# A change to a kernel

A Trainium2 kernel in Tile. Each change is traced through the code before it is run; then its result is given, and at the end why.

## The inputs

From the reference program:

~~~python
D_MODEL = 1024
BATCH = 1
SEQ = 512
DEPTH = 1
N_HEADS = 8
HEAD_DIM = 64
N_KV = 2
GQA = N_HEADS // N_KV
CMP_BLOCK = 32
CMP_STRIDE = 16
SLC_BLOCK = 64
N_SLC = 16
WINDOW = 512
Q_BLOCK = 128
SLC_Q_BLOCK = 64
FORCE_SCORE = 1e4
SCALE = 1.0 / math.sqrt(HEAD_DIM)
CONV_WIDTH = D_MODEL
CONV_K = 3
D_FF = 4 * D_MODEL
EPS = 1e-6
NEG_INF = -1e30
QW = N_HEADS * HEAD_DIM
KVW = N_KV * HEAD_DIM
SPLITS = (QW, KVW, KVW, KVW, KVW, KVW, KVW, 3 * N_HEADS,
          CONV_WIDTH, CONV_WIDTH, CONV_WIDTH, D_MODEL, D_MODEL)
PROJ_WIDTH = sum(SPLITS)
SPLIT_POINTS = tuple(int(v) for v in np.cumsum(SPLITS)[:-1])
kernel_name = "hybrid_nsa_shortconv_gated_block"
_drawn_inputs = setup_inputs
def setup_inputs(seed: int = 0) -> dict:
    key = jax.random.key(seed)
    ks = jax.random.split(key, 16)
    nrm = jax.random.normal
    L = DEPTH
    return {
        "x": nrm(ks[0], (BATCH, SEQ, D_MODEL), jnp.float32),
        "norm1_g": 1.0 + 0.1 * nrm(ks[1], (L, D_MODEL), jnp.float32),
        "w_in": nrm(ks[2], (L, D_MODEL, PROJ_WIDTH), jnp.float32) * D_MODEL ** -0.5,
        "q_norm_g": 1.0 + 0.1 * nrm(ks[3], (L, HEAD_DIM), jnp.float32),
        "k_norm_g": 1.0 + 0.1 * nrm(ks[4], (L, 3, HEAD_DIM), jnp.float32),
        "cmp_pos_k": 0.1 * nrm(ks[5], (L, CMP_BLOCK, HEAD_DIM), jnp.float32),
        "cmp_pos_v": 0.1 * nrm(ks[6], (L, CMP_BLOCK, HEAD_DIM), jnp.float32),
        "w_cmp_k": nrm(ks[7], (L, CMP_BLOCK * HEAD_DIM, HEAD_DIM), jnp.float32) * (CMP_BLOCK * HEAD_DIM) ** -0.5,
        "w_cmp_v": nrm(ks[8], (L, CMP_BLOCK * HEAD_DIM, HEAD_DIM), jnp.float32) * (CMP_BLOCK * HEAD_DIM) ** -0.5,
        "conv_w": nrm(ks[9], (L, CONV_K, CONV_WIDTH), jnp.float32) * CONV_K ** -0.5,
        "w_branch_a": nrm(ks[10], (L, QW, D_MODEL), jnp.float32) * QW ** -0.5,
        "w_branch_b": nrm(ks[11], (L, CONV_WIDTH, D_MODEL), jnp.float32) * CONV_WIDTH ** -0.5,
        "w_out": nrm(ks[12], (L, D_MODEL, D_MODEL), jnp.float32) * D_MODEL ** -0.5,
        "norm2_g": 1.0 + 0.1 * nrm(ks[13], (L, D_MODEL), jnp.float32),
        "w_up": nrm(ks[14], (L, D_MODEL, D_FF), jnp.float32) * D_MODEL ** -0.5,
        "w_down": nrm(ks[15], (L, D_FF, D_MODEL), jnp.float32) * D_FF ** -0.5,
    }
def setup_inputs(seed=0):
    import zlib
    import numpy as np
    out = dict(_drawn_inputs(seed))
    spreads = {}
    factors = {'q_norm_g': 3.747, 'k_norm_g': 4.887, 'cmp_pos_k': 8.0}
    for name, (base, spread) in spreads.items():
        noise = np.random.default_rng([zlib.crc32(name.encode()), seed]).standard_normal(out[name].shape)
        drawn = base * np.exp(spread * noise) if base else spread * noise
        out[name] = __import__('jax').numpy.asarray(drawn.astype(out[name].dtype))
    for name, factor in factors.items():
        out[name] = (out[name] * factor).astype(out[name].dtype)
    return out
~~~

## The kernel

This version passes the check below. Parts that the changes do not touch are left out, as marked.

~~~python
from contextlib import ExitStack
import concourse.bass as bass
import concourse.tile as tile
from concourse import mybir
F32 = mybir.dt.float32
F32R = mybir.dt.float32r
AF = mybir.ActivationFunctionType
ALU = mybir.AluOpType
AX = mybir.AxisListType
PSUM = bass.MemoryType.PSUM
P = 128
S = 512
DM = 1024
NH = 8
HD = 64
NT = S // P
NKO = DM // P
NFF = 4 * DM // P
EPS = 1e-6
NEG = -1.0e30
WMAX = 1024
Q0, KC0, VC0, KS0, VS0, KW0, VW0, G0 = 0, 512, 640, 768, 896, 1024, 1152, 1280
CB0, CC0, CX0, GA0, GB0 = 1304, 2328, 3352, 4376, 5400
C_POSK, C_POSV, C_GQ, C_GK, C_CW = 0, 16, 32, 33, 36
C_QS, C_SL, C_DD, C_DR, C_DC, C_MK, C_ID = 60, 68, 76, 588, 1100, 1228, 1356
C_G1 = C_ID + P
C_ALL = C_G1 + NKO
class Weights:
    def __init__(self, nc, raw, hl, flat, plan):
        self.nc, self.raw, self.hl, self.flat = nc, raw, hl, flat
        self.plan = plan
        self.at = 0
        self.loaded = {}
        self.parts = {}
        self.nl = 0
        self.wide = 1 << 30
        self.home = {}
        self.depth = 2
        self.step = 0
        self.ns = 0
    def dram(self, n):
        src = self.flat[self.at : self.at + P * n].rearrange("(p n) -> p n", p=P)
        self.at += P * n
        return src
    def load_to(self, i):
        while self.nl <= min(i, len(self.plan) - 1):
            e = self.plan[self.nl]
            n = e.shape[1]
            t = self.raw.tile([P, WMAX], F32, name="w_raw", tag="w_raw")
            for v in [slice(0, 512), slice(512, n)] if self.nl == 0 else [slice(0, n)]:
                self.nc.sync.dma_start(t[:, v], e[:, v])
            self.loaded[self.nl] = t[:, :n]
            self.nl += 1
    def split_step(self):
        nc, k = self.nc, self.ns
        if k >= len(self.plan):
            return
        if self.step == 0:
            self.load_to(k)
            pool = self.home.get(k, self.hl)
            hi = pool.tile([P, WMAX], F32R, name="w_hi", tag="w_hi")
            lo = pool.tile([P, WMAX], F32R, name="w_lo", tag="w_lo")
            self.parts[k] = (hi, lo)
        hi, lo = self.parts[k]
        t = self.loaded[k]
        n = t.shape[1]
        if k >= self.wide:
            v = slice(0, n)
        else:
            v = slice(0, n // 2) if self.step < 2 else slice(n // 2, n)
        if self.step % 2 == 0:
            nc.scalar.activation(hi[:, v], t[:, v], AF.Copy)
        else:
            nc.vector.tensor_tensor(lo[:, v], t[:, v], hi[:, v].bitcast(F32), ALU.subtract)
        self.step = (self.step + 1) % (2 if k >= self.wide else 4)
        if self.step == 0:
            self.loaded.pop(k)
            self.ns += 1
            self.load_to(self.ns + self.depth)
    def split_to(self, i):
        while self.ns <= min(i, len(self.plan) - 1):
            self.split_step()
    def get(self, i):
        self.split_to(i)
        return self.parts[i]
def layer(tc, flat, sizes, x, cst, wck, wcv, g2, out):
    nc = tc.nc
    top = ExitStack()
    def pool(name, bufs=1, psum=False, side=None, dram=False):
        kw = dict(name=name, bufs=bufs, reuse_waits="tile")
        if psum:
            kw["space"] = PSUM
        if dram:
            kw["space"] = bass.MemoryType.DRAM
        if side:
            kw["side"] = side
        es = ExitStack()
        p = es.enter_context(tc.tile_pool(**kw))
        return p, es.close
# ... lines 100 to 104 left out
    qkv, close_qkv = pool("qkv")
    sp, close_sp = pool("sp", side="right")
    pre, close_pre = pool("pre")
    ps_t, close_ps_t = pool("ps_t", 2, psum=True, side="left")
    ps_tr, close_ps_tr = pool("ps_tr", 2, psum=True, side="left")
    ps_acc, close_ps_acc = pool("ps_acc0", 4, psum=True, side="left")
    W = Weights(nc, wraw, whl, flat, [])
    W.plan = [W.dram(n) for n in sizes]
    dr, close_dr = pool("dr", dram=True)
    sums = []
    W.wide = len(W.plan)
    for g in range(4):
        for what in ("u", "d"):
            b11, b12, b21, b22 = (W.dram(2048) for _ in range(4))
            t1, t2, t3, t4 = t = [
                dr.tile([P, 2048], F32, name=f"t{what}{k + 1}_{g}") for k in range(4)
            ]
            sums.append([[m[:, v : v + 1024] for m in (b11, b12, b22, b21, *t)]
                         for v in (0, 1024)])
            def half(c, *ms):
                return [m[:, c * 1024 : (c + 1) * 1024] for m in ms]
            if what == "d":
                for m in (b11, b21, t1, t2, b22, t3, t4):
                    W.plan += half(0, m) + half(1, m)
            elif g:
                for c in range(2):
                    W.plan += half(c, b11, t1, t2, b22, t3, b21, t4)
            else:
                W.plan += half(0, b11, b21) + half(1, b11, b21) + half(0, t1) + half(1, t1) + half(0, t2, b22, t3)
                W.plan += half(1, t2) + half(0, t4) + half(1, t3, b22, t4)
    xs = [sp.tile([P, DM], F32, name=f"x{c}") for c in range(NT)]
    busy = sp.tile([P, 256], mybir.dt.int32, name="busy")
    nc.gpsimd.iota(busy, [[17749, 256]], base=1065353216, channel_multiplier=7001)
    busy = busy.bitcast(F32)
    cs = qkv.tile([P, C_ID], F32, name="cs")
    q_ss = qkv.tile([P, NT, NH], F32, name="q_ss")
    k_ss = qkv.tile([P, NT, 4], F32, name="k_ss")
    gq8 = qkv.tile([P, NH], F32, name="gq8")
    cst_s = qkv.tile([P, NT, NH], F32, name="cst_s")
    nst = qkv.tile([P, 4, 2, NT], F32, name="nst")
    qkv.tile([P, 56], F32, name="even")
    ident_g1 = cp.tile([P, P + NKO], F32, name="ident_g1")
    ident, g1t = ident_g1[:, :P], ident_g1[:, P:]
    warm_eps = cp.tile([P, 2], F32, name="warm_eps")
    warm, eps = warm_eps[:, 0:1], warm_eps[:, 1:2]
    nc.vector.memset(warm, 1.0)
    nc.vector.memset(eps, EPS)
    nc.scalar.activation(warm, warm, AF.Sqrt)
    def load_x(c):
        nc.sync.dma_start(xs[c], x[c * P : (c + 1) * P, :])
    nc.sync.dma_start(xs[0][:, :512], x[0:P, :512])
    nc.scalar.dma_start(ident_g1, cst[:, C_ID:])
    W.load_to(1)
    load_x(1)
    nc.sync.dma_start(xs[0][:, 512:], x[0:P, 512:])
    W.load_to(3)
    wck_t = pre.tile([P, 16, HD], F32, name="wck_t")
    wcv_t = pre.tile([P, 16, HD], F32, name="wcv_t")
    junk = sp.tile([P, DM], F32, name="junk")
    tx = sp.tile([P, DM], F32, name="tx")
    st1 = cp.tile([P, NT], F32, name="st1")
    xh = xtp.tile([P, NKO, S], F32R, name="xh")
    xl = xtp.tile([P, NKO, S], F32R, name="xl")
    def rms_scale(dst, ss, n):
        nc.scalar.activation(dst, ss, AF.Sqrt, scale=1.0 / n, bias=eps[: dst.shape[0]])
        nc.vector.reciprocal(dst, dst)
    idle = ps_acc.tile([P, 512], F32, name="acc", tag="acc")
    for _ in range(3):
        nc.tensor.matmul(idle[:, :256], busy[:, :P], busy, start=True, stop=True)
    g1p = [ps_t.tile([P, 512], F32, name="g1p", tag="acc") for _ in range(2)]
    for ko in range(NKO):
        o = ko % 4 * P
        nc.tensor.transpose(
            g1p[ko // 4][:, o : o + P], g1t[:, ko : ko + 1].to_broadcast([P, P]), ident
        )
    def norm_half(c, b):
        v = slice(b * 512, b * 512 + 512)
        nc.vector.scalar_tensor_tensor(
            xs[c][:, v], xs[c][:, v], st1[:, c : c + 1], g1p[b], op0=ALU.mult, op1=ALU.mult
        )
    def square(c):
        nc.scalar.activation(junk, xs[c], AF.Square, accum_out=st1[:, c : c + 1])
    def scale_rows(c):
        for b in range(2):
            norm_half(c, b)
    first = [ps_acc.tile([P, 4, P], F32, name="acc", tag="acc") for _ in range(2)]
    def first_square(b, ss):
        v = slice(b * 512, b * 512 + 512)
        nc.scalar.activation(junk[:, v], xs[0][:, v], AF.Square, accum_out=ss)
    def first_rows(b):
        v = slice(b * 512, b * 512 + 512)
        nc.vector.tensor_tensor(xs[0][:, v], xs[0][:, v], g1p[b], ALU.mult)
        for k in range(4):
            ko = 4 * b + k
            nc.tensor.transpose(first[b][:, k, :], xs[0][:, ko * P : (ko + 1) * P], ident)
    def part(c, b, src):
        return xh[:, 4 * b : 4 * b + 4, c * P : (c + 1) * P], xl[:, 4 * b : 4 * b + 4, c * P : (c + 1) * P], src[b]
    def high(c, b, src):
        h, _, m = part(c, b, src)
        nc.scalar.activation(h, m, AF.Copy)
    def low(c, b, src):
        h, l, m = part(c, b, src)
        nc.vector.tensor_tensor(l, m, h.bitcast(F32), ALU.subtract)
    def parts(c, src):
        for b in range(2):
            high(c, b, src)
            low(c, b, src)
    def blocks(m):
        return [m[:, b * 512 : b * 512 + 512].rearrange("p (k t) -> p k t", t=P) for b in range(2)]
    def transposed(src):
        pts = []
        for b in range(2):
            pt = ps_tr.tile([P, 4, P], F32, name="ptr", tag="tr")
            for k in range(4):
                ko = 4 * b + k
                nc.tensor.transpose(pt[:, k, :], src[:, ko * P : (ko + 1) * P], ident)
            pts.append(pt)
        return pts
    def scale_blocks(c, dst, src):
        row = busy[:, c * P : (c + 1) * P].unsqueeze(1).to_broadcast([P, 4, P])
        for d, m in zip(dst, src):
            nc.vector.tensor_tensor(d, m, row, ALU.mult)
    def mm3(ps, a, b, start, stop, **kw):
        nc.tensor.matmul(ps, a[0], b[0], start=start, stop=False, **kw)
        nc.tensor.matmul(ps, a[0], b[1], start=False, stop=False, **kw)
        nc.tensor.matmul(ps, a[1], b[0], start=False, stop=stop, **kw)
    q_sb = pre.tile([P, NT, 512], F32, name="q_sb")
    sq = pre.tile([P, 512], F32, name="sq")
    first_square(0, st1[:, 0:1])
    first_rows(0)
    W.split_step()
    high(0, 0, first)
    W.split_step()
    low(0, 0, first)
    W.split_to(0)
    load_x(2)
    load_x(3)
    nc.sync.dma_start(cs, cst[:, :C_ID])
    nc.sync.dma_start(wck_t, wck.rearrange("p (l e) -> p l e", e=HD))
    nc.sync.dma_start(wcv_t, wcv.rearrange("p (l e) -> p l e", e=HD))
    W.split_step()
    W.split_step()
    for b in range(2):
        v = slice(b * 512, b * 512 + 512)
        nc.vector.tensor_tensor(tx[:, v], xs[1][:, v], g1p[b], ALU.mult)
    W.split_to(1)
    first_square(1, warm)
    nc.gpsimd.tensor_tensor(st1[:, 0:1], st1[:, 0:1], warm, ALU.add)
    def xpart(ko, c):
        t = slice(c * P, (c + 1) * P)
        return xh[:, ko, t], xl[:, ko, t]
    q_ps = {}
    def q_product(c, ko, order=((0, 0), (0, 1), (1, 0))):
        if c not in q_ps:
            q_ps[c] = ps_acc.tile([P, 512], F32, name="acc", tag="acc")
        hl = W.get(ko // 2)
        w = slice(ko % 2 * 512, ko % 2 * 512 + 512)
        x2 = xpart(ko, c)
        for i, j in order:
            nc.tensor.matmul(
                q_ps[c], x2[i], hl[j][:, w],
                start=ko == 0 and (i, j) == (0, 0), stop=ko == NKO - 1 and (i, j) == order[-1],
            )
    late = ((0, 0), (1, 0), (0, 1))
    def q_products(c, kp):
        for ko in (2 * kp, 2 * kp + 1):
            q_product(c, ko)
    def q_finish(c):
        ps = q_ps[c]
        r = 1.0 if c > 1 else st1[:, c : c + 1]
        nc.scalar.activation(q_sb[:, c, :], ps, AF.Copy, scale=r)
        nc.scalar.activation(sq, ps, AF.Square, scale=r)
        nc.vector.tensor_reduce(
            q_ss[:, c, :], sq.rearrange("p (h d) -> p h d", d=HD), AX.X, ALU.add
        )
    q_product(0, 0)
    q_product(0, 1, late)
    q_product(0, 2, late)
    q_product(0, 3, late[:2])
    second = transposed(tx)
    q_product(0, 3, late[2:])
    high(1, 0, second)
    low(1, 0, second)
    high(1, 1, second)
    q_products(1, 0)
    first_rows(1)
    W.split_to(2)
    high(0, 1, first)
    low(0, 1, first)
    low(1, 1, second)
    q_products(1, 1)
    W.split_to(3)
    q_products(0, 2)
    square(1)
    square(2)
    rms_scale(st1[:, 0:3], st1[:, 0:3], DM)
    scale_rows(2)
    for dst, src in zip(blocks(tx), second):
        nc.scalar.activation(dst, src, AF.Copy)
    q_products(1, 2)
    pt = ps_tr.tile([P, 4, P], F32, name="ptr", tag="tr")
    for c in range(2):
        nc.tensor.transpose(pt[:, c, :], st1[:, c : c + 1].to_broadcast([P, P]), ident)
    nc.scalar.activation(busy, pt[:, 0:2, :].rearrange("p c t -> p (c t)"), AF.Copy)
    scale_blocks(0, blocks(xs[0]), first)
    square(3)
    rms_scale(st1[:, 3:4], st1[:, 3:4], DM)
    q_products(0, 3)
    parts(2, transposed(xs[2]))
    scale_rows(3)
    q_finish(0)
    q_products(1, 3)
    q_finish(1)
    q_products(2, 0)
    parts(0, blocks(xs[0]))
    q_products(2, 1)
    parts(3, transposed(xs[3]))
    scale_blocks(1, blocks(tx), blocks(tx))
    parts(1, blocks(tx))
    for c, kp in ((2, 2), (2, 3), (3, 0), (3, 1), (3, 2), (3, 3)):
        q_products(c, kp)
        if c == 3 and kp < 3:
            W.split_to(4 + kp)
        if kp == 3:
            q_finish(c)
    rms_scale(q_ss, q_ss, HD)
    for c in range(NT):
        v = q_sb[:, c, :].rearrange("p (h d) -> p h d", d=HD)
        (nc.gpsimd if c % 2 else nc.vector).tensor_tensor(
            v, v, q_ss[:, c, :].unsqueeze(2).to_broadcast([P, NH, HD]), ALU.mult
        )
    close_sp()
    W.depth = 4
    zp, close_zp = pool("zp", side="right")
    cvp, close_cvp = pool("cvp", 2, side="right")
    def sums_late(u):
        for (k, m), (k2, m2) in zip(((4, 0), (6, 1), (5, 2), (7, 3)), ((4, 1), (6, 2), (5, 4), (7, 5))):
            for h in u:
                nc.scalar.dma_start(h[k], h[m])
                nc.gpsimd.dma_start(h[k2], h[m2], accum_op=ALU.add)
                yield
    def sums_by_dma(sets):
        for u in sets:
            for k, m in ((4, 0), (6, 1), (5, 2), (7, 3)):
                for h in u:
                    nc.sync.dma_start(h[k], h[m])
                    yield
            for k, m in ((4, 1), (6, 2), (5, 4), (7, 5)):
                for h in u:
                    nc.gpsimd.dma_start(h[k], h[m], accum_op=ALU.add)
                    yield
    def sums_by_dve(sets, bufs):
        jobs = [h for u in sets for h in u] + [None]
        move = nc.sync.dma_start
        def add(a, b):
            nc.vector.tensor_tensor(a, a, b, ALU.add)
# ... lines 361 to 376 left out
    def background(steps, pace):
        for _ in bg[0]:
            pass
        bg[:] = steps, pace, 0.0
    def tick(us):
        bg[2] += us
        while bg[2] >= bg[1]:
            bg[2] -= bg[1]
            next(bg[0], None)
# ... lines 386 to 389 left out
    def later(k, fn):
        due.append((pos[0] + k, fn))
    def slot(us=None):
        pos[0] += 1
        tick(each[0] if us is None else us)
        for d in [d for d in due if d[0] <= pos[0]]:
            due.remove(d)
            d[1]()
        if items and items[0][0] <= pos[0]:
            items.pop(0)[1]()
    def drain():
        while items or due:
            slot(0)
    def tile_t(ci, rhs, nko, psp, tag="acc"):
        ps = psp.tile([P, S], F32, name="acc", tag=tag)
        tile_t_into(ps, ci, rhs, nko)
        return ps
    def tile_t_into(ps, ci, rhs, nko, n0=0, n1=S, ahead=2):
        hi, lo = W.get(ci)
        for ko in range(nko):
            w = slice(ko * P, (ko + 1) * P)
            mm3(
                ps[:, n0:n1],
# ... lines 413 to 417 left out
            if W.ns <= ci + ahead and ko % 2 == 0:
                W.split_step()
            slot()
        W.split_to(ci + ahead)
    KAB = {}
    for nm in ("ka", "kb", "va", "vb"):
        KAB[nm] = pre.tile([P, 8, 2, 32], F32, name=nm)
        if nm[1] == "b":
            nc.gpsimd.memset(KAB[nm][:, :, :, 31:32], 0.0)
    def cmp_rows(ps, nm, cpos):
        k = 0
        for half, ab in enumerate("ab"):
            dst = KAB[nm + ab]
            n = 32 - half
            for g in range(2):
                for par in range(2):
                    o = slice(par * HD, (par + 1) * HD)
                    src = ps[g * HD : (g + 1) * HD, :].rearrange(
                        "d (c l two) -> d two l c", two=2, l=8
# ... lines 437 to 446 left out
    kn = pre.tile([P, NT, 4, 2, HD], F32, name="kn")
    gates = cp.tile([P, NT, 24], F32, name="gates")
    V = qkv.tile([P, NT, 4, 2, HD], F32R, name="V")
    KS1 = [qkv.tile([P, 2 * S], F32R, name=f"KS1_{i}") for i in range(2)]
    KS2 = [qkv.tile([P, 2 * S], F32R, name=f"KS2_{i}") for i in range(2)]
    QS = [qkv.tile([P, S], F32R, name=f"QS_{h}") for h in range(NH)]
    nc.vector.tensor_scalar(
        gq8, cs[:, C_QS : C_QS + NH], cs[:, C_GQ : C_GQ + 1], None, op0=ALU.mult
    )
    def q_item(hp):
        pt = ps_tr.tile([P, 4, P], F32, name="ptr", tag="tr")
        for c in range(NT):
            nc.tensor.transpose(pt[:, c, :], q_sb[:, c, hp * P : (hp + 1) * P], ident)
        flat_pt = pt.rearrange("p c t -> p (c t)")
        both = []
        for e in range(2):
            h = 2 * hp + e
            a, b = slice(e * HD, (e + 1) * HD), slice((1 - e) * HD, (2 - e) * HD)
            both.append((h, a, b, gq8[a, h : h + 1]))
        for h, a, _, sc in both:
            nc.scalar.activation(QS[h][a, :], flat_pt[a, :], AF.Copy, scale=sc)
        for h, a, b, sc in both:
            nc.vector.scalar_tensor_tensor(
                QS[h][b, :], flat_pt[a, :], sc, QS[h][a, :].bitcast(F32),
                op0=ALU.mult, op1=ALU.subtract,
            )
    def k_item(i):
        br, g = i // 2, i % 2
        pt = ps_tr.tile([P, 4, P], F32, name="ptr", tag="tr")
        for c in range(NT):
            nc.tensor.transpose(
                pt[:, c if br else NT - 1 - c, :],
                kn[:, c, i, :, :].rearrange("p a d -> p (a d)"),
                ident,
            )
        flat_pt = pt.rearrange("p c t -> p (c t)")
# ... lines 483 to 485 left out
        nc.vector.scalar_tensor_tensor(
            k2, flat_pt, sc, k1.bitcast(F32), op0=ALU.mult, op1=ALU.subtract
        )
    kcn = pre.tile([64, 2, HD], F32, name="kcn")
    vcn = pre.tile([64, 2, HD], F32R, name="vcn")
    kc_ss = pre.tile([64, 1], F32, name="kc_ss")
    KC = qkv.tile([P, 2, 2, 32], F32R, name="KC")
    VC = qkv.tile([P, 2, 2, HD], F32R, name="VC")
    nc.gpsimd.memset(VC.bitcast(F32), 0.0)
    def compress(ps, nm, w):
        for l in range(16):
            src = KAB[nm + "ab"[l // 8]][:, l % 8, :, :].rearrange("p g c -> p (g c)")
            nc.tensor.matmul(ps, src, w[:, l, :], start=(l == 0), stop=(l == 15))
    def cmp_k():
        ps = ps_tr.tile([P, S], F32, name="ptr", tag="tr")
        compress(ps[:64, :HD], "k", wck_t)
        nc.scalar.activation(kcn[:, 0, :], ps[:64, :HD], AF.Square, accum_out=kc_ss)
        rms_scale(kc_ss, kc_ss, HD)
        for a in range(2):
            nc.vector.tensor_scalar(kcn[:, a, :], ps[:64, :HD], kc_ss, None, op0=ALU.mult)
    def cmp_v():
        ps = ps_tr.tile([P, S], F32, name="ptr", tag="tr")
        compress(ps[:64, :HD], "v", wcv_t)
        nc.scalar.activation(vcn[:, 0, :], ps[:64, :HD], AF.Copy)
        nc.vector.tensor_tensor(
            vcn[:, 1, :], ps[:64, :HD], vcn[:, 0, :].bitcast(F32), ALU.subtract
        )
        for g in range(2):
            src = vcn[32 * g : 32 * g + 32, :, :].bitcast(F32)
            nc.scalar.activation(VC[32 * g : 32 * g + 32, g, :, :], src, AF.Copy)
            nc.vector.tensor_copy(VC[64 + 32 * g : 96 + 32 * g, g, 0, :], src[:, 0, :])
    def cmp_kt():
        pt = ps_tr.tile([P, 4, P], F32, name="ptr", tag="tr")
        nc.tensor.transpose(pt[:, 0, :64], kcn.rearrange("p a d -> p (a d)"), ident[:64, :64])
        sc = cs[:, C_GK : C_GK + 1]
        src = pt[:, 0, :64].rearrange("p (g c) -> p g c", g=2)
        nc.scalar.activation(KC[:, :, 0, :], src, AF.Copy, scale=sc)
        nc.vector.scalar_tensor_tensor(
            KC[:, :, 1, :], src, sc, KC[:, :, 0, :].bitcast(F32), op0=ALU.mult, op1=ALU.subtract
        )
    def kv_gemm(ci):
        acc = [ps_acc.tile([P, 512], F32, name="acc", tag="acc") for _ in range(NT)]
        for kp in range(4):
            hi, lo = W.get(ci + kp)
            W.split_to(ci + kp + 2)
            for k in range(2):
                ko = 2 * kp + k
                w = slice(k * 268, (k + 1) * 268)
                for c in range(NT):
                    mm3(acc[c][:, :268], xpart(ko, c), (hi[:, w], lo[:, w]), ko == 0, ko == NKO - 1)
                slot(1.45)
        return acc
# ... lines 538 to 544 left out
    for c in range(NT):
        kraw = acc[c][:, :256].rearrange("p (b d) -> p b d", d=HD)
        nc.scalar.activation(sq[:, :256], acc[c][:, :256], AF.Square)
        nc.scalar.activation(kn[:, c, :, 0, :], kraw, AF.Copy)
        nc.scalar.activation(gates[:, c, 0:12], acc[c][:, 256:268], AF.Copy)
# ... lines 550 to 553 left out
    for c in range(NT):
        r = k_ss[:, c, :].unsqueeze(2).to_broadcast([P, 4, HD])
        nc.vector.tensor_tensor(kn[:, c, :, 1, :], kn[:, c, :, 0, :], r, ALU.mult)
        nc.gpsimd.tensor_tensor(kn[:, c, :, 0, :], kn[:, c, :, 0, :], r, ALU.mult)
    ps = tile_t(ci, (xh, xl), NKO, ps_t)
    ci += 1
# ... lines 560 to 581 left out
    pcs = [ap.tile([P, NH, 32], F32, name=f"pc{c}") for c in range(NT)]
    pct = [ap.tile([P, S], F32R, name=f"pct{r}") for r in range(4)]
    pbuf = [
        [ap.tile([P, P * (c + 1)], F32, name=f"p{b}_{c}") for c in range(1, NT)] for b in range(2)
    ]
    p0buf = [ap.tile([P, P], F32, name=f"pz{b}") for b in range(4)]
    def p_of(u, c):
        return pbuf[u % 2][c - 1] if c else p0buf[u % 4]
    ptb = [[ap.tile([P, 1408], F32R, name=f"pt{b}{i}") for i in range(2)] for b in range(2)]
    for t in ptb[0] + ptb[1]:
        nc.gpsimd.memset(t[:, 0:P].bitcast(F32), 0.0)
    nc.scalar.activation(gates, gates, AF.Exp, scale=-1.0)
    nc.vector.tensor_scalar(gates, gates, 1.0, None, op0=ALU.add)
    def cmp_scores(c):
        t = slice(c * P, (c + 1) * P)
        ps = ps_sc.tile([P, NH, 2, 32], F32, name="scc", tag="sc")
        for h in range(NH):
            g = h // 4
            nc.tensor.matmul(
                ps[:, 2 * (h % 4) + g, :, :], QS[h][:, t], KC[:, g, :, :].rearrange("p a c -> p (a c)"),
                start=True, stop=True,
# ... lines 603 to 611 left out
        nc.vector.tensor_reduce(s, pc, AX.X, ALU.max)
        nc.gpsimd.tensor_tensor(pc, pc, sb, ALU.subtract)
        nc.gpsimd.tensor_tensor(pc, pc, sl, ALU.mult)
        def second():
            nc.scalar.activation(pc, pc, AF.Exp)
            nc.gpsimd.tensor_tensor(pc, pc, mk, ALU.mult)
        def third():
            nc.vector.tensor_reduce(s, pc, AX.X, ALU.add)
            s_ = s.rearrange("p (r g) -> p r g", g=2)
            gt = gates[:, c, 0:NH].rearrange("p (g r) -> p r g", g=2)
            nc.vector.scalar_tensor_tensor(s_, s_, 1.0e-30, gt, op0=ALU.max, op1=ALU.mult)
            nc.vector.reciprocal(s, s)
            nc.gpsimd.tensor_tensor(pc, pc, sb, ALU.mult)
        later(3, second)
        later(6, third)
    def cmp_pt(k):
        pt = ps_tr.tile([P, 4, P], F32, name="ptr", tag="tr")
        for c in range(NT):
            nc.tensor.transpose(
                pt[:, c, :],
                pcs[c][:, 4 * k : 4 * k + 4, :].rearrange("p r c -> p (r c)"),
                ident,
            )
        flat_pt = pt.rearrange("p c t -> p (c t)")
        both = [(flat_pt[64 * i : 64 * i + 64], pct[2 * k + i]) for i in range(2)]
        for src, to in both:
            nc.scalar.activation(to[:64], src, AF.Copy)
        for src, to in both:
            nc.vector.tensor_tensor(to[64:], src, to[:64].bitcast(F32), ALU.subtract)
    units = [(h, br) for h in range(NH) for br in range(2)]
    oT = zp.tile([P, 4, S], F32, name="oT")
    pv_now = [None]
    def u_scores(u, c):
        h, br = units[u]
        n = P * (c + 1)
        a, b = (S - n, S + P) if c == 0 else (S, S + n) if br else (S - n, S)
        t = slice(c * P, (c + 1) * P)
        ps = ps_sc.tile([P, S], F32, name="sc", tag="sc")
        for k, ks in enumerate((KS1, KS2)):
            nc.tensor.matmul(
                ps[:, : b - a], QS[h][:, t], ks[h // 4][:, a:b], start=k == 0, stop=k == 1
            )
        def soft(v, src):
            p = p_of(v, c)
            mn, sm = (nst[:, v % 4, k, c : c + 1] for k in range(2))
            dd = C_DD + S - n if c == 0 or units[v][1] else C_DR
            nc.vector.tensor_tensor_reduce(
                p, src, cs[:, dd : dd + n], -(2.0 ** -(h + 1)), 3.0e38,
                op0=ALU.add, op1=ALU.min, accum_out=mn,
            )
            later(1, lambda: nc.scalar.activation(
                p, p, AF.Exp, scale=-1.0, bias=mn, accum_out=sm
            ))
        if c == 0:
            for k in range(2):
                soft(u + k, ps[:, k * P : (k + 1) * P])
        else:
            soft(u, ps[:, :n])
        def norm(c0):
            r = nst[:, u % 4, 1, c0 : c0 + 2]
            nc.vector.scalar_tensor_tensor(
                r, r, 1.0e-30, gates[:, c0 : c0 + 2, (br + 1) * NH + h], op0=ALU.max, op1=ALU.mult
            )
            nc.vector.reciprocal(r, r)
            for k in (c0 + 1, c0):
                nc.gpsimd.tensor_scalar(
                    p_of(u, k), p_of(u, k), nst[:, u % 4, 1, k : k + 1], 1.0,
                    op0=ALU.mult, op1=ALU.mult,
                )
        if c == 2 or c == br:
            later(3, lambda: norm(2 if c == 2 else 0))
    PT_AT = {3: 128, 2: 256, 1: 512, 0: 896}
    def u_trans(u, grp):
        br = units[u][1]
        pth, ptl = ptb[u % 2]
        pt = ps_tr.tile([P, S], F32, name="ptu", tag="tr")
        n = 0
        for j in grp:
            for c in range(j, NT):
                k = j if br else c - j
                nc.tensor.transpose(
                    pt[:, n : n + P], p_of(u, c)[:, k * P : (k + 1) * P], ident
                )
                n += P
        at = slice(PT_AT[grp[0]], PT_AT[grp[0]] + n)
        nc.scalar.activation(pth[:, at], pt[:, :n], AF.Copy)
        later(1, lambda: nc.vector.tensor_tensor(
            ptl[:, at], pt[:, :n], pth[:, at].bitcast(F32), ALU.subtract
        ))
    def u_pv(u, js):
# ... lines 702 to 704 left out
        if br == 0 and js[0] == 0:
            pv_now[0] = ps_pv.tile([P, S], F32, name="pv", tag="pv")
        pv = pv_now[0]
        for j in js:
            at, q0 = (0, 256) if j == 3 else (PT_AT[j], j * P)
            w = S - q0
            v = V[:, j, br * 2 + g, :, :].rearrange("p a d -> p (a d)")
            nc.tensor.matmul(
                pv[:, q0:], v, pth[:, at : at + w], start=(br == 0 and j == 0), stop=False
            )
            nc.tensor.matmul(
                pv[:HD, q0:], v[:, :HD], ptl[:, at : at + w], start=False, stop=False
            )
    def u_fin(u):
        h = units[u][0]
        g, r = h // 4, h % 4
        pv = pv_now[0]
        v = VC[:, g, :, :].rearrange("p a d -> p (a d)")
        nc.tensor.matmul(pv, v, pct[r], start=False, stop=True)
        o = oT[(h % 2) * HD : (h % 2 + 1) * HD, h // 2, :]
        nc.scalar.activation(o, pv[HD:, :], AF.Copy)
        nc.vector.tensor_tensor(o, pv[:HD, :], o, ALU.add)
    nu = len(units)
    seq, ends = [], []
    CMP_AT = [(0, 1), (0, 3), (1, 3), (2, 3)]
    for u in range(nu + 2):
        s = [lambda c=c, u=u: u_scores(u, c) for c in (3, 2, 1, 0)[: 4 - u % 2]] if u < nu else []
        t, f = [], []
        if 1 <= u <= nu:
# ... lines 734 to 749 left out
    def together(fs):
        return lambda: [f() for f in fs]
# ... lines 752 to 758 left out
    z = zp.tile([P, NKO, S], F32, name="z")
    us = [cvp.tile([P, S + 2], F32, name=f"u{b}", bufs=1) for b in range(2)]
    for u in us:
        nc.gpsimd.memset(u[:, 0:2], 0.0)
    for j in range(NKO):
        u = us[j % 2]
        cw = [cs[:, C_CW + 3 * j + k : C_CW + 3 * j + k + 1] for k in range(3)]
        y = cvp.tile([P, S], F32, name="y", tag="y", bufs=1)
# ... lines 767 to 769 left out
        def conv_u(u=u, y=y, ps=ps_x, cw=cw):
            nc.vector.tensor_tensor(u[:, 2:], ps, y, ALU.mult)
            nc.gpsimd.tensor_scalar(y, u[:, 2:], cw[2], 1.0, op0=ALU.mult, op1=ALU.mult)
        def conv_y(k, u=u, y=y, cw=cw):
            nc.vector.scalar_tensor_tensor(
                y, u[:, k : k + S], cw[k], y, op0=ALU.mult, op1=ALU.add
            )
        later(1, conv_u)
        later(4, lambda f=conv_y: f(1))
        later(6, lambda f=conv_y: f(0))
        ps_b = tile_t(ci + 2, (xh, xl), NKO, ps_t)
        later(1, lambda j=j, y=y, ps=ps_b: nc.vector.tensor_tensor(z[:, j, :], ps, y, ALU.mult))
        ci += 3
    drain()
# ... lines 784 to 787 left out
    zh = bp.tile([P, NKO, S], F32R, name="zh")
    zl = bp.tile([P, NKO, S], F32R, name="zl")
    oh = bp.tile([P, 4, S], F32R, name="oh")
    ol = bp.tile([P, 4, S], F32R, name="ol")
    mp, close_mp = pool("mp", side="right")
    mh = mp.tile([P, NKO, S], F32R, name="mh")
    ml = mp.tile([P, NKO, S], F32R, name="ml")
    mp.tile([P, 88], F32, name="even")
    bgp, close_bgp = pool("bgp", side="right")
    gp, close_gp = pool("gp", 2)
    def split(hi, lo, src):
        nc.scalar.activation(hi, src, AF.Copy)
        nc.vector.tensor_tensor(lo, src, hi.bitcast(F32), ALU.subtract)
    for n in range(NKO):
        sg = []
        for i in range(2):
            ps = tile_t(ci, (xh, xl), NKO, ps_t)
            s = gp.tile([P, S], F32, name=f"sg{i}", tag=f"sg{i}")
# ... lines 806 to 814 left out
        ps = tile_t(ci, (oh, ol), 4, ps_t)
        nc.vector.tensor_tensor(sg[0], ps, sg[0], ALU.mult)
        ps = tile_t(ci + 1, (zh, zl), NKO, ps_t)
        nc.vector.tensor_tensor(sg[1], ps, sg[1], ALU.mult)
        nc.vector.tensor_tensor(sg[0], sg[0], sg[1], ALU.add)
        split(mh[:, n, :], ml[:, n, :], sg[0])
        ci += 2
        if n == 0:
            r = [t[:, k : k + 2, :].rearrange("p a t -> p (a t)") for t, k in
                 ((z, 0), (z, 2), (z, 4), (z, 6), (oT, 0), (oT, 2))]
            r += [bgp.tile([P, 1024], F32, name=f"bg{k}") for k in range(2)]
# ... lines 826 to 829 left out
    NP = 4
    hp_, close_hp = pool("hp")
    hp_.tile([P, 8], F32, name="apart")
    hA = [hp_.tile([P, 3, 4, 256], F32R, name=f"hA{i}") for i in range(2)]
    hp_.tile([P, 120], F32, name="even")
    x1 = [hp_.tile([P, DM], F32, name=f"x1_{c}") for c in range(NT)]
    np_, close_np = pool("np")
    ht = np_.tile([P, 4, 4, 256], F32, name="ht")
    g2b = np_.tile([P, DM], F32, name="g2b")
    hn = [np_.tile([P, DM], F32, name=f"hn{b}") for b in range(2)]
    wo, close_wo = pool("wo", 2)
    W.home = {ci + 6: wo, ci + 7: wo}
    st2 = cp.tile([P, NT, 2], F32, name="st2")
# ... lines 843 to 846 left out
    def part(t, ko, c):
        s = slice(c * P, (c + 1) * P)
        return t[0][:, ko, s], t[1][:, ko, s]
    def res_add(c, nh, ps, o=0, n=512):
        v = x1[c][:, nh * 512 + o : nh * 512 + o + n]
        nc.vector.tensor_tensor(v, ps, v, ALU.add)
        return v
    def tok_gemm(ci, act, after, tok_outer, mid=None):
        if not tok_outer:
            acc = [ps_acc.tile([P, 512], F32, name="acc", tag="acc") for _ in range(NT)]
            for kp in range(4):
                hi, lo = W.get(ci + kp)
                W.split_to(ci + kp + 2)
                for k in range(2):
                    ko = 2 * kp + k
                    w = slice(k * 512, (k + 1) * 512)
                    tick(2.9)
                    for c in range(NT):
# ... lines 865 to 868 left out
        else:
            for c in range(NT):
                ps = ps_acc.tile([P, 512], F32, name="acc", tag="acc")
                for kp in range(4):
                    hi, lo = W.get(ci + kp)
                    for k in range(2):
                        ko = 2 * kp + k
                        w = slice(k * 512, (k + 1) * 512)
                        mm3(ps, part(act, ko, c), (hi[:, w], lo[:, w]), ko == 0, ko == NKO - 1)
                        if (c, ko) == (NT - 1, 6):
                            mid(c - 1)
                    tick(1.45)
                    if (c, kp) in ((2, 0), (2, 1), (3, 0)):
                        W.split_to(W.ns)
                after(c, ps)
                if 0 < c < NT - 1:
                    mid(c - 1)
    def o_first(c, ps):
        v = res_add(c, 0, ps)
        nc.scalar.activation(hn[c % 2][:, :512], v, AF.Square, accum_out=st2[:, c, 0:1])
    def o_second(c, ps):
        v = res_add(c, 1, ps)
        nc.scalar.activation(hn[c % 2][:, 512:], v, AF.Square, accum_out=st2[:, c, 1:2])
        if c == NT - 1:
            h_sum(S3, 0, 2, ALU.subtract, slice(0, P))
        r, r2 = st2[:, c, 0:1], st2[:, c, 1:2]
        nc.vector.tensor_scalar(r2, r2, 1.0 / DM, EPS, op0=ALU.mult, op1=ALU.add)
        nc.scalar.activation(r, r, AF.Sqrt, scale=1.0 / DM, bias=r2)
        nc.vector.reciprocal(r, r)
        nc.vector.scalar_tensor_tensor(hn[c % 2], x1[c], r, g2b, op0=ALU.mult, op1=ALU.mult)
    def h_chunk(c):
        th, o = c // 2, c % 2 * P
        o = slice(o, o + P)
        for kk in range(2):
            pt = ps_tr.tile([P, 4, P], F32, name="ptr", tag="tr")
            for k in range(4):
                ko = 4 * kk + k
                nc.tensor.transpose(pt[:, k, :], hn[c % 2][:, ko * P : (ko + 1) * P], ident)
            v = pt.rearrange("p (a h) t -> p h a t", h=2)
            a = slice(2 * kk, 2 * kk + 2)
            nc.scalar.activation(ht[:, 2 * th : 2 * th + 2, a, o], v, AF.Copy)
            if th:
                v, d = v[:, 1, :, :], [t[:, A22, a, o] for t in hA]
            else:
                d = [t[:, 0:2, a, o] for t in hA]
            nc.scalar.activation(d[0], v, AF.Copy)
            nc.vector.tensor_tensor(d[1], v, d[0].bitcast(F32), ALU.subtract)
    HT = {S2: 0, S4: 1, S3: 2, S1: 3}
    def h_sum(s_, i, j, op, o=slice(0, 256)):
        nc.vector.tensor_tensor(ht[:, HT[s_], :, o], ht[:, i, :, o], ht[:, j, :, o], op)
    def h_parts(s_, o=slice(0, 256)):
        hi, lo = (t[:, HT[s_], :, o] for t in hS)
        nc.scalar.activation(hi, ht[:, HT[s_], :, o], AF.Copy)
        nc.vector.tensor_tensor(lo, ht[:, HT[s_], :, o], hi.bitcast(F32), ALU.subtract)
    tok_gemm(ci, (mh, ml), o_first, False)
    def o_mid(c):
        h_chunk(c)
        if c == 2:
            h_sum(S1, 2, 3, ALU.subtract, slice(0, P))
    tok_gemm(ci + 4, (mh, ml), o_second, True, mid=o_mid)
    ci += 8
# ... lines 930 to 934 left out
    hS = [hs_.tile([P, 4, 4, 256], F32R, name=f"hS{i}") for i in range(2)]
    hs_.tile([P, 80], F32, name="even")
    gp2, close_gp2 = pool("gp2", side="right")
    def h_of(s_, kp):
        if s_ < S3:
            return [t[:, s_, kp, :] for t in hA]
        return [t[:, HT[s_], kp, :] for t in hS]
    act, close_up = [], None
    def open_act():
        nonlocal close_up
        close_np()
        up, close_up = pool("up")
        act.extend(up.tile([P, NP, 7, 256], F32R, name=f"u{i}") for i in "hl")
    class Quad:
        def __init__(self, q):
            self.q = q
            self.y, self.x = (
                ps_acc.tile([P, 2, 256], F32, name="uacc", tag="acc") for _ in range(2)
            )
            self.t = {}
        def mm(self, ps, s_, start):
            nonlocal ci
            hi, lo = W.get(ci)
            for r in range(2):
                for kp in range(4):
                    w = slice((4 * r + kp) * P, (4 * r + kp + 1) * P)
                    mm3(ps[:, r, :], (hi[:, w], lo[:, w]), h_of(s_, kp),
                        start and r == 0 and kp == 0, r == 1 and kp == 3, skip_group_check=True)
                    if W.ns <= ci + 3 and kp % 2 == 0:
                        W.split_step()
                    slot()
            W.split_to(ci + 3)
            ci += 1
        def keep(self, nm, ps):
            self.t[nm] = gp2.tile([P, 2, 256], F32, name=nm, tag=nm, bufs=1 + (nm == "p5"))
            nc.scalar.activation(self.t[nm], ps, AF.Copy)
        def dst(self, i, v):
            q = 2 * (self.q % 2)
            return act[i][:, q : q + 2, v, :]
        def square(self, d):
            if self.q < 2:
                nc.scalar.activation(d, d, AF.Relu)
                nc.scalar.activation(d, d, AF.Square)
                return
            nc.vector.scalar_tensor_tensor(d, d, 0.0, d, op0=ALU.max, op1=ALU.mult)
        def high(self, v, src):
            nc.scalar.activation(self.dst(0, v), src, AF.Copy)
        def low(self, v, src):
            nc.vector.tensor_tensor(
                self.dst(1, v), src, self.dst(0, v).bitcast(F32), ALU.subtract
            )
        def block(self, v, d, a, b, op, k=0, sq=2):
            nc.vector.tensor_tensor(d, a, b, op)
            later(sq, lambda: self.square(d))
            later(4 + k, lambda: self.high(v, d))
            later(6 + k, lambda: self.low(v, d))
        def p1(self):
            self.mm(self.y, A11, True)
            self.keep("p1", self.y)
        def p2(self, k=0, sq=2):
            self.mm(self.x, A12, True)
            self.a11 = gp2.tile([P, 2, 256], F32, name="a11", tag="a11", bufs=2)
            self.block(A11, self.a11, self.x, self.t["p1"], ALU.add, k, sq)
        def p5(self):
            self.z = ps_t.tile([P, 2, 256], F32, name="uz", tag="acc")
            self.mm(self.z, S1, True)
            self.keep("p5", self.z)
        def p6(self):
            self.mm(self.y, S2, False)
            self.keep("u2", self.y)
        def p3(self):
            self.mm(self.z, S4, False)
            self.G = gp2.tile([P, 2, 6, 256], F32, name="G", tag="G")
            k = 8 if self.q == 0 else 0
            self.block(A12, self.g(A12), self.z, self.t["u2"], ALU.subtract, k, 2 + k // 2)
        def p7(self):
            self.mm(self.y, S3, False)
            self.a22 = gp2.tile([P, 2, 256], F32, name="a22", tag="a22")
            self.block(A22, self.a22, self.t["p5"], self.y, ALU.subtract)
        def p4(self):
# ... lines 1015 to 1017 left out
            if self.q < 2:
                nc.scalar.activation(a21, a21, AF.Square)
            else:
                nc.vector.scalar_tensor_tensor(
                    a21, self.y, 0.0, a21, op0=ALU.max, op1=ALU.mult
                )
            def sum_(d, a, b, op):
                nc.vector.tensor_tensor(self.g(d), a, b, op)
            def parts(k, a, b=None):
                v = slice(a, (b or a) + 1)
                src = self.G[:, :, v.start - 1 : v.stop - 1, :]
                later(k, lambda: self.high(v, src))
                later(k + 2, lambda: self.low(v, src))
            later(1, lambda: sum_(S1, a21, self.a22, ALU.subtract))
# ... lines 1032 to 1047 left out
        def g(self, v):
            return self.G[:, :, v - 1, :]
# ... lines 1050 to 1079 left out
    def st_down(ci, last):
        def two(psp, tag):
            return [psp.tile([P, 512], F32, name="dacc", tag=tag) for _ in range(2)]
        each[0] = 0.68
        x, z, y = two(ps_acc, "acc"), two(ps_acc, "acc"), two(ps_tr, "tr")
        def add(c, nh, ps, op, done=False, o=0, n=512):
            v = x1[c][:, nh * 512 + o : nh * 512 + o + n]
            nc.vector.tensor_tensor(v, v, ps[:, o : o + n], op)
            if last and done:
                o += nh * 512
                nc.sync.dma_start(out[c * P : (c + 1) * P, o : o + n], v)
# ... lines 1091 to 1112 left out
            def after(j, o=0, n=512):
                for h, nh, op, done in reads:
                    add(h + j, nh, ps[j], op, done, o, n)
# ... lines 1116 to 1143 left out
    def add(m):
        k, n = m.shape
        out.append(np.ascontiguousarray(m.reshape(k // P, P, n).transpose(1, 0, 2)).reshape(P, -1))
    def cols(w, c0, n=P):
        return w[:, c0 : c0 + n]
# ... lines 1149 to 1196 left out
    return qs, sl, dd, dr, dc, mk, np.eye(P, dtype=f)
def kernel(**inputs):
# ... lines 1199 to 1205 left out
    def pos(m):
        return m.reshape(16, 2, HD).transpose(1, 2, 0).reshape(P, 16)
    def wc(m):
        return np.ascontiguousarray(m.reshape(16, P, HD).transpose(1, 0, 2)).reshape(P, 16 * HD)
    gq = np.tile(a["q_norm_g"][0], 2).reshape(P, 1)
    gk = np.tile(a["k_norm_g"][0].T, (2, 1))
# ... lines 1212 to 1225 left out
    t = {k: nc.dram_tensor(k, v.shape, F32, kind="ExternalInput").ap() for k, v in arrays.items()}
    out = nc.dram_tensor("y_out", (S, DM), F32, kind="ExternalOutput").ap()
# ... lines 1228 to 1232 left out
~~~

## The check

Each version is built for the chip and then run in the instruction-level simulator with its race detector on. The run must end, and the outputs must be finite and agree with the reference within bounds. A version can fail by a data race, a semaphore race, a deadlock, NaN or inf, wrong values, a read of memory that it has not written, or a refusal by the build. The simulator fills memory that was never written with NaN and refuses most reads of bytes that still belong to an earlier tile. Tile gives a tile its slot at its first write; tiles of one tag take their slots in the order in which the code first writes them, while other ready work may be reordered; a deadlock over slots is found when the kernel is built.

## Change 1, to the kernel above

~~~diff
--- before.py
+++ after.py
@@ -152,16 +152,21 @@
     nc.scalar.activation(warm, warm, AF.Sqrt)
     def load_x(c):
         nc.sync.dma_start(xs[c], x[c * P : (c + 1) * P, :])
-    nc.sync.dma_start(xs[0][:, :512], x[0:P, :512])
+    def load_half(c, b):
+        v = slice(b * 512, b * 512 + 512)
+        nc.sync.dma_start(xs[c][:, v], x[c * P : (c + 1) * P, v])
+    load_half(0, 0)
     nc.scalar.dma_start(ident_g1, cst[:, C_ID:])
+    load_half(1, 0)
     W.load_to(1)
-    load_x(1)
-    nc.sync.dma_start(xs[0][:, 512:], x[0:P, 512:])
+    load_half(0, 1)
+    load_half(1, 1)
     W.load_to(3)
     wck_t = pre.tile([P, 16, HD], F32, name="wck_t")
     wcv_t = pre.tile([P, 16, HD], F32, name="wcv_t")
     junk = sp.tile([P, DM], F32, name="junk")
     tx = sp.tile([P, DM], F32, name="tx")
+    st2 = sp.tile([P, 2], F32, name="st2")
     st1 = cp.tile([P, NT], F32, name="st1")
     xh = xtp.tile([P, NKO, S], F32R, name="xh")
     xl = xtp.tile([P, NKO, S], F32R, name="xl")
@@ -188,15 +193,18 @@
         for b in range(2):
             norm_half(c, b)
     first = [ps_acc.tile([P, 4, P], F32, name="acc", tag="acc") for _ in range(2)]
-    def first_square(b, ss):
+    second = [ps_tr.tile([P, 4, P], F32, name="ptr", tag="tr") for _ in range(2)]
+    raw = (first, second)
+    def half_square(c, b):
         v = slice(b * 512, b * 512 + 512)
-        nc.scalar.activation(junk[:, v], xs[0][:, v], AF.Square, accum_out=ss)
-    def first_rows(b):
+        nc.scalar.activation(junk[:, v], xs[c][:, v], AF.Square, accum_out=(st1, st2)[b][:, c : c + 1])
+    def half_scale(c, b):
         v = slice(b * 512, b * 512 + 512)
-        nc.vector.tensor_tensor(xs[0][:, v], xs[0][:, v], g1p[b], ALU.mult)
+        nc.vector.tensor_tensor((xs[0], tx)[c][:, v], xs[c][:, v], g1p[b], ALU.mult)
+    def half_turn(c, b):
         for k in range(4):
             ko = 4 * b + k
-            nc.tensor.transpose(first[b][:, k, :], xs[0][:, ko * P : (ko + 1) * P], ident)
+            nc.tensor.transpose(raw[c][b][:, k, :], (xs[0], tx)[c][:, ko * P : (ko + 1) * P], ident)
     def part(c, b, src):
         return xh[:, 4 * b : 4 * b + 4, c * P : (c + 1) * P], xl[:, 4 * b : 4 * b + 4, c * P : (c + 1) * P], src[b]
     def high(c, b, src):
@@ -230,26 +238,28 @@
         nc.tensor.matmul(ps, a[1], b[0], start=False, stop=stop, **kw)
     q_sb = pre.tile([P, NT, 512], F32, name="q_sb")
     sq = pre.tile([P, 512], F32, name="sq")
-    first_square(0, st1[:, 0:1])
-    first_rows(0)
+    for c in range(2):
+        half_square(c, 0)
+        half_scale(c, 0)
+        half_turn(c, 0)
     W.split_step()
     high(0, 0, first)
     W.split_step()
     low(0, 0, first)
+    high(1, 0, second)
+    low(1, 0, second)
     W.split_to(0)
     load_x(2)
     load_x(3)
     nc.sync.dma_start(cs, cst[:, :C_ID])
     nc.sync.dma_start(wck_t, wck.rearrange("p (l e) -> p l e", e=HD))
     nc.sync.dma_start(wcv_t, wcv.rearrange("p (l e) -> p l e", e=HD))
-    W.split_step()
-    W.split_step()
-    for b in range(2):
-        v = slice(b * 512, b * 512 + 512)
-        nc.vector.tensor_tensor(tx[:, v], xs[1][:, v], g1p[b], ALU.mult)
     W.split_to(1)
-    first_square(1, warm)
-    nc.gpsimd.tensor_tensor(st1[:, 0:1], st1[:, 0:1], warm, ALU.add)
+    for c in range(2):
+        half_square(c, 1)
+    nc.gpsimd.tensor_tensor(st1[:, 0:2], st1[:, 0:2], st2, ALU.add)
+    for c in range(2):
+        half_scale(c, 1)
     def xpart(ko, c):
         t = slice(c * P, (c + 1) * P)
         return xh[:, ko, t], xl[:, ko, t]
@@ -277,25 +287,23 @@
         nc.vector.tensor_reduce(
             q_ss[:, c, :], sq.rearrange("p (h d) -> p h d", d=HD), AX.X, ALU.add
         )
-    q_product(0, 0)
-    q_product(0, 1, late)
+    for ko in range(2):
+        order = ((0, 0), (0, 1), (1, 0)) if ko == 0 else late
+        for c in range(2):
+            q_product(c, ko, order[:2])
+        for c in range(2):
+            q_product(c, ko, order[2:])
     q_product(0, 2, late)
-    q_product(0, 3, late[:2])
-    second = transposed(tx)
-    q_product(0, 3, late[2:])
-    high(1, 0, second)
-    low(1, 0, second)
-    high(1, 1, second)
-    q_products(1, 0)
-    first_rows(1)
+    q_product(0, 3, late)
+    for c in range(2):
+        half_turn(c, 1)
     W.split_to(2)
-    high(0, 1, first)
-    low(0, 1, first)
-    low(1, 1, second)
+    for c in range(2):
+        high(c, 1, raw[c])
+        low(c, 1, raw[c])
+    W.split_to(3)
     q_products(1, 1)
-    W.split_to(3)
     q_products(0, 2)
-    square(1)
     square(2)
     rms_scale(st1[:, 0:3], st1[:, 0:3], DM)
     scale_rows(2)
~~~

### Trace

1. Hunks in order.
 - Loads: `load_x(1)` and the second half of `xs[0]` become four `load_half` calls on the sync queue. They touch `xs[0]`, `xs[1]`, columns 0:512 and 512:1024.
 - New tile `st2 = sp.tile([P, 2], F32)`.
 - `second` is now created early as two `ps_tr` tiles, tag "tr". `raw = (first, second)`. `first_square`/`first_rows` become `half_square`, `half_scale`, `half_turn`.
 - Start: half 0 of rows 0 and 1 is squared, scaled and transposed. `high(1,0)` and `low(1,0)` are early. The tail sums for both rows use `st2` through one gpsimd add over `st1[:, 0:2]`.
 - Products: ko 0 and 1 interleave c=0 and c=1. `half_turn(c, 1)` follows. `transposed(tx)`, `q_products(1, 0)` and `square(1)` go. `W.split_to(3)` moves ahead of `q_products(1, 1)`.

2. Loads. With c=0, b=0 the DMA is `x[0:128, 0:512]`. The others are `x[128:256, 0:512]`, `x[0:128, 512:1024]` and `x[128:256, 512:1024]`. All of `xs[0]` and `xs[1]` is filled once, in disjoint pieces. Two DMAs on one queue have no completion order by the Trainium skill's DMA page, but no piece overlaps another, and each compute reader depends on its own piece through Tile's access tracking. `W.load_to(1)` and `W.load_to(3)` keep their relative order, so the plan entries take "w_raw" slots in the same sequence.

3. Is `st2` written before it is read, and under the right name? `half_square(c, b)` selects `(st1, st2)[b][:, c : c + 1]`. Trips: (0,0) writes `st1[:,0]`, (1,0) writes `st1[:,1]`, (0,1) writes `st2[:,0]`, (1,1) writes `st2[:,1]`. Then `tensor_tensor(st1[:, 0:2], st1[:, 0:2], st2, ALU.add)` reads exactly those four columns. A later `st2 = cp.tile([P, NT, 2], ...)` rebinds the same Python name, and the closure in `half_square` would see it. Every call of `half_square` printed lies before that rebinding, so the small tile is the one used. The operands are SBUF only, so GpSimd may take them.

4. Could the accumulator output add to old contents of `st2`, which is never set? The passing code gave `warm` as the accumulator output after `memset(warm, 1.0)` and a square root, and used the result as a plain sum. An added 1.0 would be small against 512, so this alone proves little. `st1[:, 0:1]`, however, was never initialised either, and a read of it would have been refused in the simulator. The output is therefore an overwrite, and `st2` needs no initial value.

5. Are squares taken from unscaled rows? For c=0 the scale is in place on `xs[0]`. `half_square(0,0)` precedes `half_scale(0,0)`, on columns 0:512. `half_square(0,1)` precedes `half_scale(0,1)`, on 512:1024. The ACT read followed by the DVE write is a WAR that Tile tracks. For c=1 the result goes to `tx`, and `xs[1]` stays raw. With `square(1)` removed, column 1 of `st1` is the sum of two half sums, which equals the old total up to rounding. `rms_scale(st1[:, 0:3], ...)` still finds column 2 from `square(2)`, and the gpsimd add to columns 0 and 1 is issued before it, so a RAW wait follows.

6. Slots of `ps_acc`, 4 buffers. First writes in order: `idle` (matmuls), `first[0]` (`half_turn(0,0)`), `q_ps[0]`, `q_ps[1]` (in the ko=0 loop), `first[1]` (`half_turn(0,1)`). `idle` has no reader after its three matmuls, so the fifth tile takes its slot. `first[0]`, `first[1]`, `q_ps[0]` and `q_ps[1]` are then live together: four of four. `q_ps[2]` is first written by `q_products(2, 0)`, after `scale_blocks(0, blocks(xs[0]), first)` ends `first` and `q_finish(0)` ends `q_ps[0]`. No wait depends on something behind it in a queue.

7. Slots of `ps_tr`, 2 buffers. `second[0]` is first written by `half_turn(1,0)` and `second[1]` by `half_turn(1,1)`. The next tag "tr" tile is `pt` for the `st1` broadcast transposes, written after the copy loop `zip(blocks(tx), second)`, the last read of `second`. No other "tr" tile comes between. `g1p` lives in `ps_t`, a different pool, and is held up to `scale_rows(3)` with no competing tile before it.

8. Transposes. `half_turn(1, 1)` uses ko 4 to 7 of `tx`, into `second[1][:, k, :]`, 4 × 128 fp32 = one 2 KiB bank. `half_scale(1,1)` has written `tx[:, 512:]` by then. `half_turn(0,1)` uses `xs[0][:, 512:]` scaled by `half_scale(0,1)`. The later copy from `second` into `tx` overwrites `tx` only after both turns have read it, a WAR between PE and ACT that is tracked. Contents match what `transposed(tx)` gave.

9. Does each product read filled parts? ko 0 to 3 read `xh`/`xl[:, 0:4]` at c=0 and c=1, written by `high(0,0)`, `low(0,0)`, `high(1,0)`, `low(1,0)`. Weights 0 and 1 are split by `W.split_to(0)` and `W.split_to(1)`. The upper ko blocks come from `high(c, 1, raw[c])` and `low(c, 1, raw[c])`, both ahead of `q_products(0, 2)`. The four `part` regions for c<2 are covered.

10. Count the products. ko=0: `order[:2]` is (0,0),(0,1), then (1,0). ko=1: `late[:2]` is (0,0),(1,0), then (0,1). Row 0 adds ko 2 and 3, then kp 2 and kp 3. Row 1 adds `q_products(1, 1)`, kp 2, kp 3. Each has all 8 ko with 3 terms once. `start` is true only at ko=0, (0,0), the first write of each accumulator. Could the interleaving clear the other group's written bits? By the Trainium skill's PSUM page a first matmul clears its own bank; `q_ps[0]` and `q_ps[1]` are separate tiles, each a full bank of 512 fp32, so no bits are shared. Stop falls at ko=7 in the unchanged default order.

11. Weight slots. The pool lines for "w_hi"/"w_raw" are left out. Weights 0 to 3 stay in use until the c=3 products, so entries 0 to 3 were all held at once already. Moving `W.split_to(3)` earlier creates no fifth entry: entry 4 still starts at `W.split_to(4 + kp)` with kp=0 after `q_products(3, 0)`. The load made when `ns` becomes 2 is entry 4, and the split of entry 0 is already issued by then. Removing the two bare `split_step` calls changes only where steps of entry 1 sit; `split_to(1)` completes all four.

12. PE queue against ACT and DVE: `half_turn(c,1)` waits for `half_scale(c,1)`, which needs only loaded rows and `g1p`. DVE has no earlier instruction waiting on those turns. The `low` after them waits on the turns in order. No cycle appears. Same-bank ACT and DVE reads in `high`/`low` are serialised through Tile's bank tracking.

13. Space grows by 8 bytes plus padding in `sp`, a pool closed before `zp` opens. The growth is small. `first_square` and `first_rows` have no remaining printed caller.

14. Weighing: no fault was followed to a failure. The riskiest access is the first write of `first[1]` after both `q_ps` tiles, with all four `ps_acc` slots needed; it closes because `idle` is last touched by the three matmuls at the start. The `st2` rebinding closes by call order. The forecast is that the build succeeds and the values agree.

Verdict before the run: it passes the check (chance of passing: 93 in 100).

### Result

The version passed the check.

## Why change 1 passed

A near version read memory that it had not written, or went out of bounds:

~~~text
RuntimeError: Attempt to read data for psum tensor acc_176 (id: 5) accessed memory that's potentially conflicting with
  - acc_161 (line 176, 
~~~

From that version to this one:

~~~diff
--- before.py
+++ after.py
@@ -261,9 +261,4 @@
     for c in range(2):
         half_scale(c, 1)
-    W.split_to(2)
-    for c in range(2):
-        high(c, 1, raw[c])
-        low(c, 1, raw[c])
-    W.split_to(3)
     def xpart(ko, c):
         t = slice(c * P, (c + 1) * P)
@@ -303,4 +298,9 @@
     for c in range(2):
         half_turn(c, 1)
+    W.split_to(2)
+    for c in range(2):
+        high(c, 1, raw[c])
+        low(c, 1, raw[c])
+    W.split_to(3)
     q_products(1, 1)
     q_products(0, 2)
~~~

In program order each half must be scaled, transposed, then split. The place most easily broken is the second half: `high(c, 1, raw[c])` reads `first[1]` and `second[1]`, whose only writer is `half_turn(c, 1)`. In this version `half_turn(c, 1)` for both rows stands before that loop, so Tile has a written tile, a slot and a read-after-write dependency to enforce.

The near version placed the splits right after `half_scale(c, 1)`, ahead of both turns. There `high(0, 1, raw[0])` reads `first[1]` before any write. The `tile()` call gives no slot, and no earlier write exists to wait for. The message reports a read of PSUM tensor `acc_176` conflicting with `acc_161`. Counted from the diff's hunk headers, line 176 is the line that creates `idle`, the earlier tile of the four-slot tag. The message does not name the Python variables, but the tile read, `acc_176`, fits `first[1]`, the first tile of that tag that the moved loop reads unwritten. `raw[1][1]` would have been read equally early, but no run shows that.

Once the turn comes first, `first[1]` can take the slot of `idle`, last written by the three warm-up matmuls. The deciding rule, that a tile's first write must precede its reads in the code where the simulator refuses reads of bytes that still belong to an earlier tile (it refuses most), comes from the check's text and the code.

On a chip. No chip run of this version is shown, and a pass in the simulator leaves that open.

The trace in hindsight. The forecast was right. Steps 6, 8 and 12 decided it: they place the first write of `first[1]` in `half_turn(0,1)`, with `low` behind the turns, though no step states plainly that a split before the turn would read an unwritten tile.

Step 1 is false: "`load_x(1)` and the second half of `xs[0]` become four"; the first-half load is replaced too, three DMAs becoming four. Step 12 is false: "needs only loaded rows and `g1p`"; for c=0 the in-place write must also wait for `half_square(0,1)`, as step 5 implies. No cycle follows, since that square depends on no second-half turn.

Step 11 rested on left-out pool lines for weight slots. The pass settles the doubts over weight slots, at the build, and over the unset `st2`, in the simulator.

To carry over. When tiles are created early and their writer and reader helpers are moved separately, check for each half that the transpose writing the PSUM tile stands in the code before the first copy that reads it.
